# A change to a kernel

A Trainium2 kernel in Tile. Each change is traced through the code before it is run; then its result is given, and at the end why.

## The inputs

From the reference program:

~~~python
D_MODEL = 2048
BATCH = 1
SEQ = 256
DEPTH = 1
CHUNK = 64
N_MIXERS = 2
N_RWKV = (DEPTH + N_MIXERS - 1) // N_MIXERS
N_MAMBA = DEPTH // N_MIXERS
RWKV_HEAD = 64
RWKV_HEADS = D_MODEL // RWKV_HEAD
LORA_DECAY = 96
LORA_ICLR = 96
LORA_VALUE = 64
LORA_GATE = 256
GN_EPS = 64e-5
SSM_INNER = 2 * D_MODEL
SSM_HEAD = 64
SSM_HEADS = SSM_INNER // SSM_HEAD
SSM_GROUPS = 8
SSM_HPG = SSM_HEADS // SSM_GROUPS
SSM_STATE = 128
SSM_CONV = 4
SSM_BC = SSM_GROUPS * SSM_STATE
SSM_CONV_DIM = SSM_INNER + 2 * SSM_BC
SSM_PROJ = SSM_INNER + SSM_CONV_DIM + SSM_HEADS
FFN_HIDDEN = 5504
FFN_CONV = 3
RMS_EPS = 1e-6
N_MOD = 6
ATTN_WIDTH = D_MODEL // 2
HEAD_DIM = 64
N_Q_HEADS = ATTN_WIDTH // HEAD_DIM
N_KV_HEADS = 2
GROUP = N_Q_HEADS // N_KV_HEADS
KV_WIDTH = N_KV_HEADS * HEAD_DIM
WINDOW = 128
BLOCK = 128
RNN_WIDTH = D_MODEL - ATTN_WIDTH
RNN_HEAD_DIM = 128
N_RNN_HEADS = RNN_WIDTH // RNN_HEAD_DIM
MIX_WIDTH = ATTN_WIDTH + RNN_WIDTH
D_FF = 4 * D_MODEL
EPS = 1e-6
def setup_inputs(seed=0):
    out = dict(first_inputs(seed))
    for name, value in second_inputs(seed + 1).items():
        if name != "x":
            out[name + "_2"] = value
    return out
def setup_inputs(seed=0):
    import zlib
    import numpy as np
    out = dict(_drawn_inputs(seed))
    spreads = {}
    factors = {'rwkv_w1': 3.418,
     'rwkv_w2': 3.391,
     'rwkv_a0': 2.79,
     'rwkv_ln_b': 8.0,
     'ffn_conv_b': 8.0,
     'rnn_lb_logits_2': 8.0,
     'rnn_norm_gain_2': 2.827,
     'attn_sinks_2': 2.728,
     'attn_out_gain_2': 3.177}
    for name, (base, spread) in spreads.items():
        noise = np.random.default_rng([zlib.crc32(name.encode()), seed]).standard_normal(out[name].shape)
        drawn = base * np.exp(spread * noise) if base else spread * noise
        out[name] = jnp.asarray(drawn.astype(out[name].dtype))
    for name, factor in factors.items():
        out[name] = (out[name] * factor).astype(out[name].dtype)
    return out
~~~

## The kernel

This version passes the check below. Parts that the changes do not touch are left out, as marked.

~~~python
from contextlib import ExitStack
import numpy as np
import concourse.bass as bass
import concourse.tile as tile
from concourse import mybir
from concourse._compat import with_exitstack
F32 = mybir.dt.float32
F32R = mybir.dt.float32r
BF16 = mybir.dt.bfloat16
U32 = mybir.dt.uint32
AF = mybir.ActivationFunctionType
ALU = mybir.AluOpType
AX = mybir.AxisListType
PSUM = bass.MemoryType.PSUM
DRAM = bass.MemoryType.DRAM
D = 2048
KD = D // 128
S = 256
NFF = 43
NUP = 64
EPS = 1e-6
GN_EPS = 64e-5
KAPPA = float(np.exp(-0.5))
LN2 = float(np.log(2.0))
R1 = 1040
HQ = 4 * R1
CQ = 2 * HQ
VEC = {}
# ... lines 29 to 38 left out
NVEC = _n
CST = {}
# ... lines 41 to 45 left out
NCST = _n
# ... lines 47 to 52 left out
SLOPE = [float(2.0 ** (-8.0 * i / 16)) for i in range(1, 17)]
# ... lines 54 to 56 left out
    def put(name, v):
        o, w = CST[name]
        a[:, o:o + w] = v
# ... lines 60 to 86 left out
class Kern:
    def __init__(self, ctx, tc, A, phases):
# ... lines 89 to 91 left out
        pool = lambda name, bufs=1, **kw: ctx.enter_context(tc.tile_pool(name=name, bufs=bufs, **kw))
# ... lines 93 to 97 left out
        self.cst = self.cp.tile([128, NCST], F32, name="cst")
        self.vec = self.cp.tile([128, NVEC], F32, name="vec")
        self.sm = self.cp.tile([128, 64], F32, name="sm")
# ... lines 101 to 103 left out
    def c(self, name):
        o, w = CST[name]
        return self.cst[:, o:o + w]
    def v(self, name, i=0, n=1):
        o, _ = VEC[name]
        return self.vec[:, o + i:o + i + n]
    def bank(self, i, shape=(128, 512), name="bk"):
        return self.ps.tile(list(shape), F32, tag=f"b{i}", name=f"{name}{i}")
    def wstart(self, items):
        self.witems = items
        self.wraw, self.wspl = {}, {}
        self.nraw = self.nspl = self.ncur = 0
        self.wb = {"raw": [], "spl": []}
        self.wlate = False
    def wgrow(self, pool, raw, spl):
        for n, k in (("raw", raw), ("spl", spl)):
            o = self.wb[n]
            self.wb[n] = [(pool, f"{n}{len(o) + i}") for i in range(k)] + o
    def wbuf(self, n, dt):
        self.wb[n].append(self.wb[n].pop(0))
        pool, tag = self.wb[n][-1]
        return [pool.tile([128, 1024], d, tag=tag + str(i), bufs=1, name=tag) for i, d in enumerate(dt)]
    def wdma(self):
        j = self.nraw
        if j >= len(self.witems):
            return
        ap, n = self.witems[j]
        t, = self.wbuf("raw", (F32,))
        self.nc.sync.dma_start(out=t[:, :n], in_=ap)
        self.wraw[j] = (t, n)
        self.nraw += 1
    def wsplit(self):
        j = self.nspl
        if j >= len(self.witems):
            return
        while self.nraw <= j:
            self.wdma()
        t, n = self.wraw.pop(j)
        hi, lo = self.wbuf("spl", (F32R, F32R))
        self.nc.scalar.copy(out=hi[:, :n], in_=t[:, :n])
        self.nc.vector.tensor_tensor(out=lo[:, :n], in0=t[:, :n], in1=hi[:, :n].bitcast(F32), op=ALU.subtract)
        self.wspl[j] = (hi, lo)
        self.nspl += 1
    def wahead(self):
        if self.wlate:
            while self.nraw < min(self.nspl + len(self.wb["raw"]), len(self.witems)):
                self.wdma()
        while self.nspl < min(self.ncur + len(self.wb["spl"]) - 1, len(self.witems)):
            self.wsplit()
        while not self.wlate and self.nraw < min(self.nspl + len(self.wb["raw"]), len(self.witems)):
            self.wdma()
    def wnext(self):
        j = self.ncur
        while self.nspl <= j:
            self.wsplit()
        self.ncur += 1
        self.wahead()
        return self.wspl.pop(j)
    def pump(self, n=1):
        for _ in range(n):
            if not self.side:
                return
            g = self.side.pop(0)
            try:
                next(g)
                self.side.append(g)
            except StopIteration:
                pass
    def drain(self):
        while self.side:
            self.pump()
    def flush(self):
        while self.deferred:
            self.deferred.pop(0)()
    def scratch(self):
        return self.hp.tile([128, 4 * D], F32, tag="hl", bufs=2, name="scratch")
    def feat(self, out, xhl, pump=0, every=4):
        nc = self.nc
        for half in range(2):
            hi, lo = self.wnext()
            for k in range(8):
                kc = half * 8 + k
                w = slice(k * 128, k * 128 + 128)
                nc.tensor.matmul(out, lhsT=hi[:, w], rhs=xhl[:, 0, kc, :], start=(kc == 0), stop=False)
                nc.tensor.matmul(out, lhsT=hi[:, w], rhs=xhl[:, 1, kc, :], start=False, stop=False)
                nc.tensor.matmul(out, lhsT=lo[:, w], rhs=xhl[:, 0, kc, :], start=False, stop=(kc == KD - 1))
                if k == 3:
                    self.flush()
                if pump and kc % every == every - 1:
                    self.pump(pump)
    def hilo(self, hi, lo, src, dve_hi=False):
        nc = self.nc
        if dve_hi:
            nc.vector.tensor_copy(out=hi, in_=src)
        else:
            nc.scalar.copy(out=hi, in_=src)
        nc.vector.tensor_tensor(out=lo, in0=src, in1=hi.bitcast(F32), op=ALU.subtract)
    def lnset(self):
        self.nc.scalar.preload_act_table_set("natural_log_exp_and_others")
    def rsqrt_(self, out, src, scale, bias):
        nc = self.nc
        self.lnset()
        nc.scalar.activation(out=out, in_=src, func=AF.Ln, scale=scale, bias=bias)
        nc.scalar.activation(out=out, in_=out, func=AF.Exp, scale=-0.5)
    def xpose(self, wk, tb, src, ssq, ncol, banks, evac):
        nc = self.nc
        rs = wk.tile([128, 1], F32, tag="rs", bufs=2, name="rs")
        nc.vector.tensor_reduce(out=rs, in_=ssq, axis=AX.X, op=ALU.add)
        self.rsqrt_(rs, rs, 1.0 / ncol, self.eps)
        dg = wk.tile([128, 128], F32, tag="dg", bufs=2, name="dg")
        nc.vector.tensor_scalar(out=dg, in0=self.c("ident"), scalar1=rs, scalar2=None, op0=ALU.mult)
        for j in range(ncol // 512):
            pt = self.bank(banks[j % len(banks)], (128, 4, 128), "xp")
# ... lines 217 to 220 left out
    def ssq_(self, wk, src, out):
        j = wk.tile([128, 512], F32, tag="junk", bufs=1, name="junk")
        self.nc.scalar.activation(out=j, in_=src, func=AF.Square, accum_out=out)
    def prep_evac(self, wk, tb, hl, gain, shift):
        nc = self.nc
        t0 = slice(tb * 128, tb * 128 + 128)
        def evac(j, pt, kc0=0):
            if shift is None:
                for i in range(4):
                    kc = j * 4 + i
                    hi = hl[:, 0, kc0 + kc, t0]
                    nc.scalar.activation(out=hi, in_=pt[:, i, :], func=AF.Copy, scale=gain(kc))
                    nc.vector.scalar_tensor_tensor(out=hl[:, 1, kc0 + kc, t0], in0=pt[:, i, :], scalar=gain(kc),
                                                   in1=hi.bitcast(F32), op0=ALU.mult, op1=ALU.subtract)
            else:
                h = wk.tile([128, 4, 128], F32, tag="hb", bufs=2, name="hb")
                for i in range(4):
# ... lines 238 to 241 left out
                    else:
                        nc.scalar.activation(out=h[:, i, :], in_=pt[:, i, :], func=AF.Identity, scale=gain(kc),
                                             bias=shift(kc))
                self.hilo(hl[:, 0, j * 4:j * 4 + 4, t0], hl[:, 1, j * 4:j * 4 + 4, t0], h[:])
        return evac
    def tok_mm(self, acc, hi, lo, shl, kc, tbs, first, last, cols):
        nc = self.nc
        for tb in tbs:
            t0 = slice(tb * 128, tb * 128 + 128)
            for i, ci in enumerate(cols):
                o = acc[tb, ci]
                w = slice(i * 512, i * 512 + 512)
                nc.tensor.matmul(o, lhsT=shl[0][:, t0], rhs=hi[:, w], start=first, stop=False)
                nc.tensor.matmul(o, lhsT=shl[0][:, t0], rhs=lo[:, w], start=False, stop=False)
                nc.tensor.matmul(o, lhsT=shl[1][:, t0], rhs=hi[:, w], start=False, stop=last)
    def epilogue(self, wk, tb, acc, G, xt, then):
        nc = self.nc
        ss = wk.tile([128, 4], F32, tag="ess", bufs=2, name="ess")
        for cb in range(4):
            self.ssq_(wk, acc[tb, cb][:], ss[:, cb:cb + 1])
        rs = wk.tile([128, 1], F32, tag="rs", bufs=2, name="rs")
        nc.vector.tensor_reduce(out=rs, in_=ss, axis=AX.X, op=ALU.add)
        self.rsqrt_(rs, rs, 1.0 / D, self.eps)
        for cb in range(4):
            w = slice(cb * 512, cb * 512 + 512)
            z = wk.tile([128, 512], F32, tag="z", bufs=2, name="z")
# ... lines 268 to 271 left out
    def ada_start(self, groups, new, ahead):
        self.aitems = [(g, i) for g in groups for i in range(8)]
        self.anew, self.aready = new, []
        for _ in range(ahead):
            self.aload()
    def aload(self):
        if self.aitems:
            g, i = self.aitems.pop(0)
            t = self.anew()
            self.nc.sync.dma_start(out=t, in_=self.A["ada"][g, i])
            self.aready.append(t)
    def ada_group(self, acc, ps, rows, share):
        nc = self.nc
        fresh = True
        if not rows:
            nc.tensor.matmul(ps, lhsT=self.zb[:], rhs=self.zb[:, 0:4], start=True, stop=False)
        pstart = rows
        for i in range(8):
            t = self.aready.pop(0)
            for e in range(2):
                kc = 2 * i + e
                sk = self.s[:, kc:kc + 1]
                w = slice(e * 512, e * 512 + 512)
                if share(kc):
                    if rows:
                        nc.tensor.matmul(ps, lhsT=sk.broadcast_to([128, 128]), rhs=t[:, w], start=pstart, stop=False)
                        pstart = False
                    else:
                        for j in range(4):
                            o = e * 512 + j * 128
                            nc.tensor.matmul(ps[:, j:j + 1], lhsT=t[:, o:o + 128], rhs=sk, start=False, stop=False)
                elif fresh:
                    nc.vector.tensor_scalar(out=acc, in0=t[:, w], scalar1=sk, scalar2=None, op0=ALU.mult)
                    fresh = False
                else:
                    nc.vector.scalar_tensor_tensor(out=acc, in0=t[:, w], scalar=sk, in1=acc, op0=ALU.mult, op1=ALU.add)
            self.aload()
            yield
        one = self.c("ones")
        if rows:
            nc.tensor.matmul(ps, lhsT=one, rhs=acc, start=pstart, stop=False)
        else:
            for j in range(4):
                nc.tensor.matmul(ps[:, j:j + 1], lhsT=acc[:, j * 128:j * 128 + 128], rhs=one[:, 0:1], start=False,
                                 stop=(j == 3))
    def ada_gate(self, wk, row, G, acc, banks, share):
        nc = self.nc
        nc.gpsimd.dma_start(out=G, in_=self.A["rows"][row + 2, :].partition_broadcast(128))
        for cb in range(4):
            w = slice(cb * 512, cb * 512 + 512)
            bt = wk.tile([2, 512], F32, tag="btrow", bufs=1, name="btrow")
            nc.sync.dma_start(out=bt[:], in_=self.A["rows"][row:row + 2, w])
            p = self.bank(banks[cb % len(banks)], (128, 512), "gr")
            yield from self.ada_group(acc, p[:], True, share)
            nc.tensor.matmul(p[:], lhsT=self.c("ones")[0:2, :], rhs=bt[:], start=False, stop=True)
            nc.vector.tensor_tensor(out=G[:, w], in0=p[:], in1=G[:, w], op=ALU.mult)
            yield
    def ada_cols(self, acc, banks, share):
        nc = self.nc
        for out, b, t in ((self.Bf, "b_shf", "t_shf"), (self.Af, "b_scf", "t_scf")):
            nc.vector.tensor_tensor(out=out[:], in0=self.v(b, 0, 16), in1=self.v(t, 0, 16), op=ALU.add)
            for q in range(4):
                p = self.bank(banks[q % len(banks)], (128, 4), "ac")
                yield from self.ada_group(acc, p[:], False, share)
                o = out[:, q * 4:q * 4 + 4]
                nc.vector.tensor_tensor(out=o, in0=p[:], in1=o, op=ALU.add)
                yield
        nc.vector.scalar_tensor_tensor(out=self.Af[:], in0=self.Af[:], scalar=1.0, in1=self.v("nffn", 0, 16),
                                       op0=ALU.add, op1=ALU.mult)
    def views(self, s, o, n, k):
        i = [0]
        def get():
            i[0] += 1
            q = o + (i[0] - 1) % k * n
            return s[:, q:q + n]
        return get
    def run(self):
# ... lines 349 to 359 left out
        items = []
        feat = lambda w: [(w[:, 0:1024], 1024), (w[:, 1024:2048], 1024)]
        if "rwkv" in ph:
            for k in range(16):
                items += [(A["w_r"][k, :, 0:1024], 1024), (A["w_r"][k, :, 1024:1792], 768)]
            for i in (14, 15):
                items += feat(A["w_rkv"][0, i])
            for i in range(4):
                items += feat(A["lora1"][i])
            for g in range(8):
                for m in (1, 2):
                    items += feat(A["w_rkv"][m, 2 * g]) + feat(A["w_rkv"][m, 2 * g + 1])
                items.append((A["lora2"][g], 1024))
            for p in range(2):
                items += [(A["w_o"][k * 128:k * 128 + 128, p * 1024:p * 1024 + 1024], 1024) for k in range(16)]
        tokw = lambda w, k: [(w[k * 128:k * 128 + 128, p * 1024:p * 1024 + 1024], 1024) for p in range(2)]
        if "ffn" in ph:
            for i in range(NFF):
                items += feat(A["ffn_in"][i]) + feat(A["ffn_in"][i + NFF])
            for k in range(NFF):
                items += tokw(A["ffn_out"], k)
        if "mix" in ph:
# ... lines 382 to 385 left out
            for i in order:
                items += feat(A["w_in2"][i])
            for p in range(2):
                items += [(A["w_out2"][k * 128:k * 128 + 128, p * 1024:p * 1024 + 1024], 1024) for k in range(16)]
        if "mlp" in ph:
            for i in range(NUP):
                items += feat(A["w_up"][i])
            for k in range(NUP):
                items += tokw(A["w_down"], k)
# ... lines 395 to 397 left out
        self.zb = self.cp.tile([128, 128], BF16, name="zb")
        nc.vector.memset(self.zb[:], 0.0)
        self.Am, self.Bm = (self.cp.tile([128, 16], F32, name=n) for n in ("Am", "Bm"))
        self.Af, self.Bf = (self.cp.tile([128, 16], F32, name=n) for n in ("Af", "Bf"))
        self.hl = None
        if "rwkv" in ph:
            self.rwkv()
        self.ps = self.ctx.enter_context(tc.tile_pool(name="ps", bufs=1, space=PSUM))
        self.wgrow(self.ctx.enter_context(tc.tile_pool(name="w2", bufs=1)), 1, 0)
        if "rwkv" not in ph:
            self.xt = self.rp.tile([128, 2, D], F32, tag="r", name="xt")
            nc.sync.dma_start(out=self.xt[:], in_=A["x"].rearrange("(b p) d -> p b d", p=128))
            nc.scalar.preload_act_table_set("natural_log_exp_and_others")
            with tc.tile_pool(name="pre", bufs=1) as wk:
                gain, shift = None, None
                if "ffn" in ph:
                    sc = self.scratch()
                    self.ada_start(range(12, 20), self.views(sc, 2 * D, 1024, 4), 4)
                    for _ in self.ada_cols(sc[:, 0:512], [0], lambda kc: kc % 2):
                        pass
                    gain, shift = self.gain_ffn()
                elif "mix" in ph:
# ... lines 420 to 422 left out
                self.hl = self.hp.tile([128, 2, KD, S], F32R, tag="hl", bufs=2, name="hl")
                for tb in range(2):
                    ss = wk.tile([128, 4], F32, tag="ess", bufs=2, name="ess")
# ... lines 426 to 435 left out
    def gain_ffn(self):
        return (lambda kc: self.Af[:, kc:kc + 1]), (lambda kc: self.Bf[:, kc:kc + 1])
    def finish(self, wk, acc, G, gain, shift, banks=((0, 1, 2, 3), (4, 5, 6, 7))):
        nc = self.nc
        if gain is None:
            hl = None
            for tb in range(2):
                def then(cb, tb=tb):
                    nc.sync.dma_start(out=self.A["out"][tb * 128:tb * 128 + 128, cb * 512:cb * 512 + 512],
                                      in_=self.xt[:, tb, cb * 512:cb * 512 + 512])
                self.epilogue(wk, tb, acc, G, self.xt, then)
            return
        hl = self.hp.tile([128, 2, KD, S], F32R, tag="hl", bufs=2, name="hl")
        for tb in range(2):
            ss = wk.tile([128, 4], F32, tag="ess2", bufs=2, name="ess2")
            def then(cb, tb=tb, ss=ss):
                self.ssq_(wk, self.xt[:, tb, cb * 512:cb * 512 + 512], ss[:, cb:cb + 1])
# ... lines 453 to 455 left out
        self.hl = hl
    def rwkv(self):
        nc, A, tc = self.nc, self.A, self.tc
        with ExitStack() as top:
            hidp = top.enter_context(tc.tile_pool(name="hid", bufs=1))
            self.hid = hidp.tile([128, 4, 2, S], F32R, name="hid")
            with tc.tile_pool(name="hpool", bufs=1) as hp, tc.tile_pool(name="pss", bufs=1, space=PSUM) as self.ps:
                hx = hp.tile([128, KD, S + 1], F32, name="hx")
                self.h, self.hs = hx[:, :, 1:S + 1], hx[:, :, 0:S]
                nc.vector.memset(hx[:, :, 0:1], 0.0)
                self.dx = hp.tile([128, KD, S], F32, name="dx")
                with tc.tile_pool(name="st", bufs=1) as self.wk:
                    xr, xw = self.start()
                with tc.tile_pool(name="m0", bufs=1) as self.wk:
                    self.mixes(xr, xw)
            with ExitStack() as st:
                self.ps = top.enter_context(tc.tile_pool(name="psr", bufs=1, space=PSUM))
                self.scan_pools(st)
                self.jit()
                self.finish_stream("s1", "s2")
            with tc.tile_pool(name="ep", bufs=1) as wk:
                self.wo_tail(wk)
    def newx(self, pool, tag, bufs):
        return pool.tile([128, 2, KD, S], F32R, tag=tag, bufs=bufs, name="mx")
    def mix2(self, n, hl, g):
        nc = self.nc
        t = self.wk.tile([128, 2, S], F32, tag="mt", bufs=2, name="mt")
        for i in range(2):
            kc = g * 2 + i
            nc.vector.scalar_tensor_tensor(out=t[:, i, :], in0=self.dx[:, kc, :], scalar=self.v("mu", n * 16 + kc),
                                           in1=self.h[:, kc, :], op0=ALU.mult, op1=ALU.add)
        self.hilo(hl[:, 0, g * 2:g * 2 + 2, :], hl[:, 1, g * 2:g * 2 + 2, :], t[:])
    def start(self):
        nc, A, wk = self.nc, self.A, self.wk
        h, dx = self.h, self.dx
        x0 = self.rp.tile([128, 2, D], F32, tag="r", name="x0")
        for tb in range(2):
            nc.sync.dma_start(out=x0[:, tb, :], in_=A["x"][tb * 128:tb * 128 + 128, :])
        self.ada_start(range(8), lambda: wk.tile([128, 1024], F32, tag="ada", bufs=6, name="ada")[:], 6)
        acc = wk.tile([128, 2, 512], F32, name="acc")
        bt = wk.tile([128, 2, 16], F32, name="bt")
        nc.vector.tensor_tensor(out=bt[:, 0, :], in0=self.v("b_shm", 0, 16), in1=self.v("t_shm", 0, 16), op=ALU.add)
        nc.vector.scalar_tensor_tensor(out=bt[:, 1, :], in0=self.v("b_scm", 0, 16), scalar=1.0,
                                       in1=self.v("t_scm", 0, 16), op0=ALU.add, op1=ALU.add)
        nc.scalar.preload_act_table_set("natural_log_exp_and_others")
        for tb in range(2):
            ss = wk.tile([128, 4], F32, tag="ess", bufs=2, name="ess")
            for cb in range(4):
                self.ssq_(wk, x0[:, tb, cb * 512:cb * 512 + 512], ss[:, cb:cb + 1])
            def evac(j, pt, tb=tb):
                nc.scalar.copy(out=h[:, j * 4:j * 4 + 4, tb * 128:128 + tb * 128], in_=pt[:])
            self.xpose(wk, tb, x0[:, tb, :], ss[:], D, [0, 1, 2, 3], evac)
        self.wahead()
        self.wlate = True
        xr, xw = self.newx(self.hp, "hl", 2), self.newx(self.hp, "hl", 2)
        cols = self.bank(7, (128, 8, 2, 2), "ac")
        rb = [self.bank(i, (128, 2, S), "r") for i in range(7)]
        for b in rb:
            nc.tensor.matmul(b[:].rearrange("p a b -> p (a b)"), lhsT=self.zb[:],
                             rhs=self.zb[:].unsqueeze(1).broadcast_to([128, 4, 128]), start=True, stop=False)
        def products(g):
            for kc in (2 * g, 2 * g + 1):
                for o, n in ((0, 8), (8, 6)):
                    hi, lo = self.wnext()
                    for q in range(n):
                        ft = o + q
                        w = slice(q * 128, q * 128 + 128)
                        out = rb[ft // 2][:, ft % 2, :]
                        e = kc == KD - 1 and ft % 2 == 1
                        nc.tensor.matmul(out, lhsT=hi[:, w], rhs=xr[:, 0, kc, :], start=False, stop=False)
                        nc.tensor.matmul(out, lhsT=hi[:, w], rhs=xr[:, 1, kc, :], start=False, stop=False)
                        nc.tensor.matmul(out, lhsT=lo[:, w], rhs=xr[:, 0, kc, :], start=False, stop=e)
                        if q % 5 == 4:
                            yield
        def prep(g):
            ab = wk.tile([128, 2, 2], F32, tag="ab", bufs=2, name="ab")
            w = slice(2 * g, 2 * g + 2)
            nc.vector.tensor_tensor(out=ab, in0=cols[:, g], in1=bt[:, :, w], op=ALU.add)
            nc.vector.tensor_tensor(out=ab[:, 1, :], in0=ab[:, 1, :], in1=self.v("nmix", 2 * g, 2), op=ALU.mult)
            for i in range(2):
                nc.scalar.activation(out=h[:, 2 * g + i, :], in_=h[:, 2 * g + i, :], func=AF.Identity,
                                     scale=ab[:, 1, i:i + 1], bias=ab[:, 0, i:i + 1])
            nc.vector.tensor_tensor(out=dx[:, w, :], in0=self.hs[:, w, :], in1=h[:, w, :], op=ALU.subtract)
            self.mix2(0, xr, g)
        pr = iter(())
        for g in range(8):
            for i, _ in enumerate(self.ada_group(acc[:, g % 2, :], cols[:, g].rearrange("p a b -> p (a b)"), False,
                                                 lambda kc: kc % 4 == 3)):
                if i > 1:
                    next(pr, None)
                if i == 3 and g:
                    self.mix2(3, xw, g - 1)
            for _ in pr:
                pass
            prep(g)
            pr = products(g)
        self.wlate = False
        self.mix2(3, xw, 7)
        for _ in pr:
            pass
        rr = self.r = self.rp.tile([128, KD, S], F32, tag="r", name="r")
        for i, b in enumerate(rb):
            self.deferred.append(lambda i=i, b=b: nc.scalar.copy(out=rr[:, 2 * i:2 * i + 2, :], in_=b[:]))
        return xr, xw
    def mixes(self, xr, xw):
        nc, wk, hid = self.nc, self.wk, self.hid
        def mix(n, hl):
            for g in range(8):
                self.mix2(n, hl, g)
                if g % 2:
                    yield
        xa = self.newx(wk, "mx0", 1)
        self.side = [mix(4, xa)]
        for ft in (14, 15):
            p = self.bank(7, (128, S), "r")
            self.feat(p[:], xr, pump=1, every=8)
            self.deferred.append(lambda p=p, ft=ft: nc.scalar.copy(out=self.r[:, ft, :], in_=p[:]))
        self.flush()
        xg = self.newx(self.hp, "hl", 2)
        self.side.append(mix(5, xg))
        def lora(i, x, func, scale):
            p = self.bank(i % 3, (128, S), "l")
            self.feat(p[:], x, pump=1, every=4)
            t = wk.tile([128, S], F32, tag="lt", bufs=2, name="lt")
            nc.scalar.activation(out=t, in_=p[:], func=AF.Tanh, scale=scale) if func else nc.scalar.copy(out=t, in_=p[:])
            if scale == 0.5:
                nc.vector.tensor_scalar(out=t, in0=t, scalar1=0.5, scalar2=0.5, op0=ALU.mult, op1=ALU.add)
            self.hilo(hid[:, i, 0, :], hid[:, i, 1, :], t)
        lora(0, xw, True, 1.0)
        xk = self.newx(self.hp, "hl", 2)
        lora(1, xa, False, 1.0)
        self.drain()
        self.side.append(mix(1, xk))
        lora(2, xg, True, 0.5)
        lora(3, xg, True, 0.5)
        xv = self.newx(self.hp, "hl", 2)
        self.side.append(mix(2, xv))
        self.drain()
        nc.scalar.preload_act_table_set("natural_log_exp_and_others")
        self.xk, self.xv = xk, xv
    def scan_pools(self, st):
        tc, nc = self.tc, self.nc
        self.sp = st.enter_context(tc.tile_pool(name="sc", bufs=1))
        z = self.T([64, 8, 64], "y")
        nc.vector.memset(z[:], 0.0)
        self.img = {}
        for i in range(2):
            for n in "PT":
                t = self.img[n, i] = self.dr.tile([1, 8 * CQ], F32, name=f"img{n}{i}")
                for hd in range(2):
                    nc.sync.dma_start(out=self.rows(t, hd), in_=z[:])
        self.Ep = self.T([128, 8, 65], "Ep")
        nc.vector.memset(self.Ep[:, :, 0:1], 1.0)
        self.half = self.T([128, 3, 16], "half")
        for i, n in enumerate(("w0", "a0", "k_a")):
            nc.vector.tensor_scalar(out=self.half[:, i, :], in0=self.v(n, 0, 16), scalar1=0.5, scalar2=None,
                                    op0=ALU.mult)
    def rows(self, t, hd):
        return bass.AP(tensor=t[:].tensor, offset=t[:].offset + hd * HQ, ap=[[64, 64], [CQ, 8], [1, 64]])
    def blocks(self, t):
        return bass.AP(tensor=t[:].tensor, offset=t[:].offset, ap=[[R1, 64], [64, 16], [1, 16]])
    def T(self, shape, tag, bufs=1):
        return self.sp.tile(list(shape), F32, tag=tag, bufs=bufs, name=tag)
    def misc(self, shape, name="mi"):
        i = self.miscb[self.nmisc % len(self.miscb)]
        self.nmisc += 1
        return self.bank(i, shape, name)
    def step(self, name, now=True):
        g = self.strm.get(name)
        if g is None:
            return False
        if not now and self.rest.get(name, 0) > 0:
            self.rest[name] -= 1
            return True
        try:
            self.rest[name] = (next(g) or 1) - 1
            return True
        except StopIteration:
            self.strm[name] = None
            return False
    def finish_stream(self, *names):
        while any([self.step(n) for n in names]):
            pass
    def jit(self):
        nc = self.nc
# ... lines 641 to 645 left out
        def nextbank(name):
            nonlocal nb
            nb += 1
            return self.bank((nb - 1) % 3, (128, 2, S), name)
        for g in range(8):
            f = self.gr[g] = {}
            j = 0
            def pump():
                nonlocal j
                self.step(("s2", "s1")[j % 2], False)
                j += 1
            for n, x in (("k", self.xk), ("v", self.xv)):
                p = nextbank("p" + n)
                for i in range(2):
                    self.feat_p(p[:, i, :], x, pump)
                def ev(n=n, p=p, f=f):
                    t = f[n] = self.T([128, 2, S], n)
                    nc.scalar.copy(out=t, in_=p[:])
                self.deferred.append(ev)
            hi, lo = self.wnext()
            for n, cols in (("w", (0,)), ("a", (1,)), ("g", (2, 3))):
                p = nextbank("z" + n)
                for i in range(2):
                    for m, ci in enumerate(cols):
                        w = slice((ci * 2 + i) * 128, (ci * 2 + i) * 128 + 128)
                        h = self.hid[:, ci]
                        e = m == len(cols) - 1
                        nc.tensor.matmul(p[:, i, :], lhsT=hi[:, w], rhs=h[:, 0, :], start=(m == 0), stop=False)
                        nc.tensor.matmul(p[:, i, :], lhsT=hi[:, w], rhs=h[:, 1, :], start=False, stop=False)
                        nc.tensor.matmul(p[:, i, :], lhsT=lo[:, w], rhs=h[:, 0, :], start=False, stop=e)
                self.flush()
                def ev(n=n, p=p, f=f, g=g):
                    t = f[n] = self.T([128, 2, S], "z" + n, 2 if n == "g" else 1)
                    if n == "g":
                        nc.scalar.copy(out=t, in_=p[:])
                        return
                    for i in range(2):
                        q = 0 if n == "w" else 1
                        nc.scalar.activation(out=t[:, i, :], in_=p[:, i, :], func=AF.Tanh, scale=0.5,
                                             bias=self.half[:, q, 2 * g + i:2 * g + i + 1])
                self.deferred.append(ev)
            self.finish_stream("s1", "s2")
            if g > 0:
# ... lines 689 to 691 left out
        self.wo(0)
    def feat_p(self, out, xhl, pump):
        nc = self.nc
        for half in range(2):
            hi, lo = self.wnext()
            for k in range(8):
# ... lines 698 to 702 left out
                if kc == 2:
                    self.flush()
                pump()
    def s1(self, g):
        nc, f = self.nc, self.gr[g]
        T = self.T
# ... lines 709 to 720 left out
        C = T([128, 2, S], "C")
# ... lines 722 to 728 left out
        rn = C
        nc.vector.tensor_scalar(out=rn, in0=p[:], scalar1=1e-24, scalar2=None, op0=ALU.max)
        self.lnset()
        nc.scalar.activation(out=rn, in_=rn, func=AF.Ln, scale=65536.0)
# ... lines 733 to 741 left out
        LA = f["LA"] = T([128, 8, 128], "LA", 2)
        LB = f["LB"] = T([128, 8, 128], "LB", 2)
# ... lines 744 to 746 left out
        nc.vector.scalar_tensor_tensor(out=LA[:, :, 0:64], in0=c8(kkr[:]), scalar=-2.0, in1=Ep[:, :, 0:64],
                                       op0=ALU.mult, op1=ALU.mult)
        nc.scalar.copy(out=LB[64:128], in_=LA[64:128])
        ecl = f["ecl"] = T([128, 8], "ecl", 2)
        nc.scalar.copy(out=ecl, in_=Ep[:, :, 64])
        yield 2
        nc.vector.scalar_tensor_tensor(out=kb[:, :, 0:64], in0=c8(ta[:]), scalar=1.0, in1=c8(kkr[:]), op0=ALU.add,
# ... lines 754 to 767 left out
        for i in range(2):
            for hd, L in ((0, LA), (1, LB)):
# ... lines 770 to 776 left out
                mb = lambda s, w: mk[s, w].unsqueeze(1).broadcast_to([64, 4, w.stop - w.start])
                nc.scalar.copy(out=Aa[hs, cs, :], in_=p[0:64, :, 0:64])
                nc.vector.tensor_tensor(out=Aq[hs, cs, :], in0=p[0:64, :, 64:128], in1=mb(slice(0, 64), slice(64, 128)),
                                        op=ALU.mult)
# ... lines 781 to 787 left out
        au = self.dr.tile([1, 8 * CQ], F32, tag="au", bufs=2, name="au")
# ... lines 789 to 791 left out
        G = T([64, 16, 16], "G")
        nc.sync.dma_start(out=G[:], in_=self.blocks(au))
        yield 2
        P = T([64, 16, 16], "PG")
# ... lines 796 to 811 left out
        for n, src in both:
            d = f[n] = T([128, 8, 64], n + "m", 2 if n == "P" else 1)
            for hd in range(2):
                nc.sync.dma_start(out=d[hd * 64:hd * 64 + 64], in_=self.rows(self.img[n, g % 2], hd))
        while self.chain < g - 1:
            assert self.step("s2")
        kA = f["kA"] = T([128, 8, 64], "kA")
        kB = f["kB"] = T([128, 8, 64], "kB")
        for i in range(2):
            cs = slice(i * 4, i * 4 + 4)
            p = self.misc((128, 4, 128))
            for c in range(4):
                nc.tensor.transpose(p[:, c, :], kb[:, i * 4 + c, :], self.c("ident"))
            nc.scalar.copy(out=kA[:, cs, :], in_=p[:, :, 0:64])
            nc.scalar.copy(out=kB[0:64, cs, :], in_=p[64:128, :, 64:128])
            nc.scalar.copy(out=kB[64:128, cs, :], in_=p[0:64, :, 64:128])
            yield
        p = self.misc((128, 2, 2, 128))
# ... lines 830 to 832 left out
        VA = f["VA"] = T([128, 2, 4, 64], "VA")
        VB = f["VB"] = T([128, 2, 4, 64], "VB")
        nc.gpsimd.memset(VA[0:64, :, 0, :], 0.0)
        nc.gpsimd.memset(VB[64:128, :, 0, :], 0.0)
        for o in range(2):
            src = slice(o * 64, o * 64 + 64)
            nc.scalar.copy(out=VA[64:128, :, o::2, :], in_=p[src, :, :, 0:64])
            nc.scalar.copy(out=VB[0:64, :, o::2, :], in_=p[src, :, :, 64:128])
        yield
    def per_head(self, out, lhsT, rhs):
        for c in range(8):
            for hd in range(2):
                h = slice(hd * 64, hd * 64 + 64)
                self.nc.tensor.matmul(out[h, c, :], lhsT=lhsT[h, c, :], rhs=rhs[h, c, :], start=True, stop=True)
    def s2(self, g):
# ... lines 848 to 850 left out
        for lev in ("lev16", "lev32"):
            p = self.misc((128, 8, 64))
            self.per_head(p, Aa, Tt)
            Y = self.T([128, 8, 64], "Y")
# ... lines 855 to 857 left out
            if lev == "lev16":
                pt = self.misc((128, 8, 64))
                self.per_head(pt, P, Y)
                nc.vector.tensor_tensor(out=Tt, in0=pt[:], in1=Tt, op=ALU.add)
            pp = self.misc((128, 8, 64))
            self.per_head(pp, Y, P)
            nc.vector.tensor_tensor(out=P, in0=pp[:], in1=P, op=ALU.add)
            yield 2
        Aq, ecl = f["Aq"], f["ecl"]
        HD = ((slice(0, 64), f["LA"], f["VA"], f["kA"]), (slice(64, 128), f["LB"], f["VB"], f["kB"]))
# ... lines 868 to 871 left out
        for c in range(4):
            ch = self.ps.tile([128, 2, 512], F32, tag="b67", name="ch")
# ... lines 874 to 877 left out
            U = self.T([128, 2, 64], "U", 2)
            nc.scalar.copy(out=U, in_=ch[:, :, 0:64])
            yield
            for i in range(2):
                for h, L, V, k in HD:
                    nc.tensor.matmul(ch[h, i, 64:128], lhsT=P[h, i * 4 + c, :], rhs=U[h, i, :], start=True, stop=True)
            for i in range(2):
                for h, L, V, k in HD:
                    nc.tensor.matmul(yT[h, i, c, :], lhsT=V[:, i, c, :], rhs=L[:, i * 4 + c, 64:128], start=False,
                                     stop=False)
                    if c and c < 3:
                        nc.tensor.matmul(ch[h, i, 128:192], lhsT=id_[h, h], rhs=V[h, i, c, :], start=True, stop=False)
            for h, L, V, k in HD:
                nc.scalar.copy(out=V[h, :, c, :], in_=ch[h, :, 64:128])
            yield
            for i in range(2):
# ... lines 894 to 910 left out
        nc.scalar.copy(out=y, in_=yT[:].rearrange("p f c t -> p f (c t)"))
# ... lines 912 to 916 left out
        nc.scalar.copy(out=y, in_=p[:])
# ... lines 918 to 931 left out
    def wo(self, p):
        nc = self.nc
        if p == 0:
            self.miscb = [4]
            self.acc = {}
            self.yhl = self.hp.tile([128, 2, KD, S], F32R, tag="hl", bufs=2, name="yhl")
# ... lines 938 to 940 left out
        else:
            q = self.ps.tile([128, 2, 512], F32, tag="b67", name="wo67")
# ... lines 943 to 945 left out
        acc, yhl = self.acc, self.yhl
        for kc in range(KD):
# ... lines 948 to 965 left out
    def wo_tail(self, wk):
        nc, A = self.nc, self.A
        self.xt = self.rp.tile([128, 2, D], F32, tag="r", name="xt")
        nc.gpsimd.dma_start(out=self.xt[:], in_=A["x"].rearrange("(b p) d -> p b d", p=128))
        sc = self.scratch()
        G = sc[:, 0:D]
        self.ada_start(range(8, 20 if "ffn" in self.phases else 12), self.views(sc, 3 * D, 1024, 2), 2)
        share = lambda kc: kc % 2
        for _ in self.ada_gate(wk, 0, G, sc[:, D:D + 512], [4, 5], share):
# ... lines 975 to 982 left out
    def tok_all(self, wk, nk, src, splits=3):
        acc = {(tb, cb): self.bank(tb * 4 + cb, (128, 512), "ta") for tb in range(2) for cb in range(4)}
        sp = {}
        def split(kc):
            t = sp[kc] = wk.tile([128, 2, S], F32R, tag="shl", bufs=splits, name="shl")
            self.hilo(t[:, 0, :], t[:, 1, :], src(kc))
        for kc in range(nk):
# ... lines 990 to 1004 left out
    def ffn(self):
        nc, tc = self.nc, self.tc
        hl = self.hl
        sc = self.scratch()
        G = sc[:, 0:D]
        with tc.tile_pool(name="ff", bufs=1) as gp:
            g = gp.tile([128, NFF, S], F32, name="g")
            with tc.tile_pool(name="fw", bufs=1) as wk:
                self.ada_start(range(20, 24), self.views(sc, 2 * D, 1024, 4), 4)
                self.side = [self.ada_gate(wk, 3, G, sc[:, D:D + 512], [6, 7], lambda kc: False)]
                def conv(p, i):
                    y = wk.tile([128, S], F32, tag="y", bufs=3, name="y")
                    cw = lambda j: self.v("cw", j * 86 + i)
                    nc.scalar.activation(out=y, in_=p[:], func=AF.Identity, scale=cw(2), bias=self.v("cb", i))
                    for j in (1, 0):
                        d = 2 - j
                        nc.vector.scalar_tensor_tensor(out=y[:, d:], in0=p[:, 0:S - d], scalar=cw(j), in1=y[:, d:],
                                                       op0=ALU.mult, op1=ALU.add)
                    return y
                gate = {}
                def ev_gate(p, i):
                    y = conv(p, i)
                    nc.scalar.activation(out=y, in_=y, func=AF.Silu)
                    gate[i] = y
                def ev_val(p, i):
                    y = conv(p, i + NFF)
                    nc.vector.tensor_tensor(out=g[:, i, :], in0=gate.pop(i), in1=y, op=ALU.mult)
# ... lines 1032 to 1038 left out
            with tc.tile_pool(name="fe", bufs=1) as wk:
# ... lines 1040 to 1042 left out
    def mix(self):
        nc, tc, A = self.nc, self.tc, self.A
        hl = self.hl
        with tc.tile_pool(name="mx", bufs=1) as wk:
            self.wk = wk
            c2 = wk.tile([128, NCST2], F32, name="c2")
            nc.sync.dma_start(out=c2[:], in_=A["cst2"])
            self.c2 = lambda n: c2[:, CST2[n][0]:CST2[n][0] + CST2[n][1]]
            G = wk.tile([128, D], F32, name="G2")
            nc.gpsimd.dma_start(out=G[:], in_=A["rows"][6, :].partition_broadcast(128))
            self.mhl = self.hp.tile([128, 2, KD, S], F32R, tag="hl", bufs=2, name="mhl")
            lb = wk.tile([128, 40], F32, name="lb")
# ... lines 1055 to 1067 left out
            self.nsink = wk.tile([128, 16], F32, name="nsink")
            nc.vector.tensor_scalar(out=self.nsink[:], in0=self.v("sink", 0, 16), scalar1=-1.0, scalar2=None,
                                    op0=ALU.mult)
            self.otok = wk.tile([128, 2, 1024], F32, name="otok")
# ... lines 1072 to 1117 left out
        for _ in range(2):
# ... lines 1119 to 1131 left out
    def M(self, shape, tag, bufs=1):
        return self.wk.tile(list(shape), F32, tag=tag, bufs=bufs, name=tag)
# ... lines 1134 to 1177 left out
    def misc2(self, shape):
        return self.misc(shape)
    def _avt(self):
        nc = self.nc
        p = self.misc((128, 2, 128))
        for b in range(2):
            nc.tensor.transpose(p[:, b, :], self.va[:, b * 128:b * 128 + 128], self.c("ident"))
        self.vt = self.M([128, 2, 128], "vt")
        nc.scalar.copy(out=self.vt, in_=p[:])
        yield
# ... lines 1188 to 1216 left out
        nc.scalar.copy(out=t, in_=p[:])
# ... lines 1218 to 1228 left out
    def _attn_out(self):
        for tb in range(2):
            ss = self.M([128, 2], "ass", 2)
            for i in range(2):
                self.ssq_(self.wk, self.otok[:, tb, i * 512:i * 512 + 512], ss[:, i:i + 1])
            yield
            self.xpose(self.wk, tb, self.otok[:, tb, :], ss[:], 1024, self.miscb,
                       self.prep_evac(self.wk, tb, self.mhl, lambda kc: self.v("attng", kc), None))
            yield
        self.adone = 8
    def _hgrn(self, h, d):
        nc = self.nc
        QF0, f, v, gate = d[0], d[1], d[2], d[3]
        KB = self.M([128, S], "KB")
        nc.vector.tensor_scalar(out=KB, in0=f, scalar1=-1.0, scalar2=1.0, op0=ALU.mult, op1=ALU.add)
        QF = self.M([128, S], "QF")
# ... lines 1245 to 1250 left out
        nc.scalar.copy(out=vt, in_=p[:])
# ... lines 1252 to 1296 left out
        nc.scalar.copy(out=o, in_=pf)
# ... lines 1298 to 1307 left out
    def mlp(self):
        nc, tc, A = self.nc, self.tc, self.A
        hl = self.hl
        sc = self.scratch()
        G = sc[:, 0:D]
        nc.gpsimd.dma_start(out=G, in_=A["rows"][7, :].partition_broadcast(128))
        with tc.tile_pool(name="up", bufs=1) as up:
            u = up.tile([128, NUP, S], F32, name="u")
            def ev(p, i):
                nc.scalar.activation(out=u[:, i, :], in_=p[:], func=AF.Relu)
                nc.vector.tensor_tensor(out=u[:, i, :], in0=u[:, i, :], in1=u[:, i, :], op=ALU.mult)
# ... lines 1319 to 1323 left out
            with tc.tile_pool(name="me", bufs=1) as wk:
                acc = self.tok_all(wk, NUP, lambda kc: u[:, kc, :])
                self.finish(wk, acc, G, None, None)
def layout(I):
    f = lambda n: np.asarray(I[n], np.float32) if np.asarray(I[n]).dtype != np.float32 else np.asarray(I[n])
    col = lambda v: np.ascontiguousarray(np.asarray(v).reshape(-1, 128).T)
    def feat(w):
        k, n = w.shape
        return np.ascontiguousarray(w.reshape(k // 128, 128, n // 128, 128).transpose(2, 1, 0, 3).reshape(n // 128, 128, k))
    def padc(w, n):
        return np.concatenate([w, np.zeros((w.shape[0], n - w.shape[1]), np.float32)], axis=1)
    def padr(w, n):
        return np.concatenate([w, np.zeros((n - w.shape[0], w.shape[1]), np.float32)], axis=0)
# ... lines 1337 to 1379 left out
def rwkv_hgrn_kernel(ctx: ExitStack, tc: tile.TileContext, A, phases=("rwkv", "ffn", "mix", "mlp")):
    with tc.manual_schedule():
        Kern(ctx, tc, A, phases).run()
def kernel(**inputs):
    import concourse.bacc as bacc
    from concourse.bass_utils import run_bass_kernel_spmd
    arrays = {f"in_{n}": a for n, a in layout(inputs).items()}
    nc = bacc.Bacc("TRN2", target_bir_lowering=False, num_devices=1)
    A = {n[3:]: nc.dram_tensor(n, a.shape, mybir.dt.from_np(a.dtype), kind="ExternalInput").ap()
         for n, a in arrays.items()}
    A["out"] = nc.dram_tensor("out", (S, D), F32, kind="ExternalOutput").ap()
    with tile.TileContext(nc) as tc:
        rwkv_hgrn_kernel(tc, A)
    r = run_bass_kernel_spmd(nc, [arrays], core_ids=[0])
    return r.results[0]["out"].reshape(1, S, D)
~~~

## The check

Each version is built for the chip and then run in the instruction-level simulator with its race detector on. The run must end, and the outputs must be finite and agree with the reference within bounds. A version can fail by a data race, a semaphore race, a deadlock, NaN or inf, wrong values, a read of memory that it has not written, or a refusal by the build. The simulator fills memory that was never written with NaN and refuses most reads of bytes that still belong to an earlier tile. Tile gives a tile its slot at its first write; tiles of one tag take their slots in the order in which the code first writes them, while other ready work may be reordered; a deadlock over slots is found when the kernel is built. The race detector takes semaphore waits and drains, with what follows from them, as order. Queue order serves between TensorE's matmuls and transposes, except in the row-tile case below; on another engine it does not order a compute instruction's write after an earlier compute instruction's read, whatever the distance. It also counts as data races, when nothing orders them, two engines on one PSUM bank and 32-partition quadrant, reads included; two matmuls from different row tiles of one tiling mode into one bank and quadrant; and two Pool instructions in which different Q7 cores both read or both write the same 16 partitions, the cores being counted from each operand's start partition. A wait on an engine's compute instruction covers its earlier compute instructions. Most reads of SBUF or PSUM bytes last written under another tensor's name are refused, padding included.

## Change 1, to the kernel above

~~~diff
--- before.py
+++ after.py
@@ -484,7 +484,10 @@
             kc = g * 2 + i
             nc.vector.scalar_tensor_tensor(out=t[:, i, :], in0=self.dx[:, kc, :], scalar=self.v("mu", n * 16 + kc),
                                            in1=self.h[:, kc, :], op0=ALU.mult, op1=ALU.add)
-        self.hilo(hl[:, 0, g * 2:g * 2 + 2, :], hl[:, 1, g * 2:g * 2 + 2, :], t[:])
+        hi = hl[:, 0, g * 2:g * 2 + 2, :]
+        nc.scalar.copy(out=hi, in_=t[:])
+        yield
+        nc.vector.tensor_tensor(out=hl[:, 1, g * 2:g * 2 + 2, :], in0=t[:], in1=hi.bitcast(F32), op=ALU.subtract)
     def start(self):
         nc, A, wk = self.nc, self.A, self.wk
         h, dx = self.h, self.dx
@@ -535,24 +538,32 @@
             for i in range(2):
                 nc.scalar.activation(out=h[:, 2 * g + i, :], in_=h[:, 2 * g + i, :], func=AF.Identity,
                                      scale=ab[:, 1, i:i + 1], bias=ab[:, 0, i:i + 1])
+            yield
             nc.vector.tensor_tensor(out=dx[:, w, :], in0=self.hs[:, w, :], in1=h[:, w, :], op=ALU.subtract)
-            self.mix2(0, xr, g)
-        pr = iter(())
+            yield from self.mix2(0, xr, g)
+            yield
+            todo.append(products(g))
+            yield from self.mix2(3, xw, g)
+        todo = []
+        def product():
+            while todo:
+                try:
+                    next(todo[0])
+                    return
+                except StopIteration:
+                    todo.pop(0)
+        pp = iter(())
         for g in range(8):
-            for i, _ in enumerate(self.ada_group(acc[:, g % 2, :], cols[:, g].rearrange("p a b -> p (a b)"), False,
-                                                 lambda kc: kc % 4 == 3)):
-                if i > 1:
-                    next(pr, None)
-                if i == 3 and g:
-                    self.mix2(3, xw, g - 1)
-            for _ in pr:
-                pass
-            prep(g)
-            pr = products(g)
+            for _ in self.ada_group(acc[:, g % 2, :], cols[:, g].rearrange("p a b -> p (a b)"), False,
+                                    lambda kc: kc % 4 == 3):
+                next(pp, None)
+                product()
+            pp = prep(g)
         self.wlate = False
-        self.mix2(3, xw, 7)
-        for _ in pr:
-            pass
+        for _ in pp:
+            product()
+        while todo:
+            product()
         rr = self.r = self.rp.tile([128, KD, S], F32, tag="r", name="r")
         for i, b in enumerate(rb):
             self.deferred.append(lambda i=i, b=b: nc.scalar.copy(out=rr[:, 2 * i:2 * i + 2, :], in_=b[:]))
@@ -561,21 +572,20 @@
         nc, wk, hid = self.nc, self.wk, self.hid
         def mix(n, hl):
             for g in range(8):
-                self.mix2(n, hl, g)
-                if g % 2:
-                    yield
+                yield from self.mix2(n, hl, g)
         xa = self.newx(wk, "mx0", 1)
         self.side = [mix(4, xa)]
         for ft in (14, 15):
             p = self.bank(7, (128, S), "r")
-            self.feat(p[:], xr, pump=1, every=8)
+            self.feat(p[:], xr, pump=1, every=2)
             self.deferred.append(lambda p=p, ft=ft: nc.scalar.copy(out=self.r[:, ft, :], in_=p[:]))
         self.flush()
+        self.drain()
         xg = self.newx(self.hp, "hl", 2)
         self.side.append(mix(5, xg))
         def lora(i, x, func, scale):
             p = self.bank(i % 3, (128, S), "l")
-            self.feat(p[:], x, pump=1, every=4)
+            self.feat(p[:], x, pump=1, every=1)
             t = wk.tile([128, S], F32, tag="lt", bufs=2, name="lt")
             nc.scalar.activation(out=t, in_=p[:], func=AF.Tanh, scale=scale) if func else nc.scalar.copy(out=t, in_=p[:])
             if scale == 0.5:
~~~

### Trace

1. The diff, hunk by hunk.
 - `mix2` becomes a generator. `hilo` is unrolled into an ACT copy to hi, one `yield`, then a DVE subtract to lo. Tag `mt` (bufs=2) is now held across the yield.
 - `prep` becomes a generator. It yields after the `h` activations and again before `todo.append(products(g))`, and it takes over `mix2(3, xw, g)`. It touches `cols` (bank 7), `ab`, `h`, `dx`, `xr`, `xw`.
 - The group loop of `start` advances `pp` and `product()` once per `ada_group` yield, and a new tail follows it. It touches banks 0–6 (`rb`), bank 7 and the weight rings.
 - `mix` delegates to `mix2`. `feat` in `mixes` pumps with every=2 (was 8), a `self.drain()` is added, and `lora` pumps with every=1 (was 4). Tags `hl`, `mx0`, `mt`.

2. Is any call of `mix2` left that builds the generator and never runs it? The printed calls are `yield from self.mix2(0, xr, g)`, `yield from self.mix2(3, xw, g)` and `yield from self.mix2(n, hl, g)`. The old direct calls, including `mix2(3, xw, 7)`, are removed. All remaining calls are driven if `prep` and `mix` are driven to their ends, which steps 3, 4 and 8 count.

3. Does `prep(g)` finish inside group g+1? `ada_group` yields 8 times, so `next(pp, None)` runs 8 times.
 - Trip i=0: `ab` and the activations, yield.
 - i=1: `dx`, the mix2(0) multiply-add and hi copy, yield.
 - i=2: lo of `xr`, yield.
 - i=3: `todo.append`, the mix2(3) multiply-add and hi copy, yield.
 - i=4: lo of `xw`, end.
 Five of eight are needed. For g=0 `pp` is `iter(())` and `todo` is empty. For g=7 the tail `for _ in pp: product()` runs `prep(7)` to its end, including the last lo of `xw`. All 16 chunks of `xr` and `xw` get hi and lo.

4. Are products lost or emitted ahead of their operand? `products(g)` yields once per weight item (q=4 for n=8, q=4 for n=6), 2 chunks × 2 items = 4 yields and five calls.
 - In group 1, `product()` runs after `next(pp)`, so i=3 makes the first call; i=4, 5, 6 make three more; i=7 hits StopIteration after the last matmul and pops. The queue is empty at the end of each of groups 1 to 7.
 - The append stands after `yield from self.mix2(0, xr, g)`, so both halves of `xr` for chunks 2g and 2g+1 are already written.
 - `products(7)` is drained by `while todo: product()`.
 The order of kc is unchanged, and `e = kc == KD - 1 and ft % 2 == 1` still falls in the last pass. `todo` is a closure variable assigned before the first `next(pp)` on a real `prep`.

5. Bank 7: the first matmul of group g+1 now precedes the read of `cols[:, g]`. That matmul is `nc.tensor.matmul(ps, lhsT=self.zb[:], rhs=self.zb[:, 0:4], start=True, stop=False)` on `cols[:, g+1]`, four other columns of the bank. Is the sum of group g destroyed? The Trainium skill's PSUM page says such a start clears bits over the bank and that bytes not written keep their data, readable by VectorE. Group g took its last matmul, `stop=(j == 3)`, before `pp = prep(g)`, so it needs its bits no more. Values are intact.

6. Can that DVE read collide with PE in bank 7? Both accesses are to the one tile `cols`, and same-bank accesses of two engines within one tile are serialized by Tile. Trip i=0 of group g+1 emits its zeroing matmuls, then the read; kc=3 comes at i=1 and its matmul is ordered after the read. Reading beside an open group also occurs in `s2`, where `ch[h, i, 128:192]` is opened with `stop=False` before `ch[h, :, 64:128]` is copied out. PE does not need `prep(g)` for the matmuls that the read waits for, so there is no cycle either.

7. Weight rings: can a tile of `wnext` be overwritten while a paused `products` still uses it? `product()` advances only `todo[0]`, so no second consumer calls `wnext` during the pause. With j the current item, `wahead` splits up to index j + len(spl) − 1, one short of the ring slot of j. The slot taken belongs to item j−1, whose matmuls are already emitted. `wlate` only swaps the order of DMAs and splits within the same limits. The ring length is set in left-out lines, but the relation does not depend on it. Closed.

8. `mixes`, pump counts. Each `mix` now has 8 yields, 9 calls.
 - every=2: kc = 1, 3, …, 15, 8 pumps in `ft=14`; the ninth falls at kc=1 of `ft=15` and emits the last lo of `xa`. The new `drain` finds nothing.
 - every=1: `kc % 1 == 0` always, 16 pumps. `lora(0, xw)` finishes mix(5, xg). `lora(1, xa)` reads a complete `xa`. `lora(2, xg)` reads a complete `xg` and finishes mix(1, xk). `xv` is finished by the closing `drain`.
 Only one mix is ever in the list. No reader precedes its writes.

9. Slots of tag `hl` (two): `xr`, `xw`, then `xg`, `xk`, `xv`. `xg` is first written at kc=0 of `lora(0)`, after `ft=15` emitted the last read of `xr`. `xk` is first written in `lora(2)`, after `lora(0)` read `xw`. `xv` comes after `lora(3)`, the last reader of `xg`. Each old tile's accessors are emitted before the new first write.

10. A sharper deadlock question: the tile of `ft=15` reuses bank 7 while the copy of `ft=14` is deferred to the flush at k=3. PE waits there for an ACT copy that is emitted later. Does a newly pumped instruction put something ahead of that copy that needs the stalled PE? Before the flush only the pump at kc=1 runs, and step 8 shows it emits one DVE subtract, whose inputs are `t` and hi of `xa`. The weight splits at the start of the half need slots read by `ft=14`. None needs `ft=15`. The copy can go, and PE resumes. In `ft=14` the pump at kc=1 emits g=0's lo and g=1's multiply-add and hi copy, all without PE.

11. Tag `mt`: `t` lives over the yield. Within one `prep` the two mix2 runs are sequential, and `yield from` lets the next begin only after the lo subtract. At most one `t` is unfinished, against two slots. `self.wk` is read when the generator runs: all of `start`'s run before the `st` pool closes, and all of `mix`'s run in `m0`. Closed.

12. Operands. hi is F32R in SBUF written by ACT, then read through `hi.bitcast(F32)` by DVE, as `hilo` has them. The slices match: [128, 2, 256] for `t`, hi and lo. `h` is activated before the `dx` subtract on every trip. ACT to DVE to PE crossings carry Tile's semaphores, whatever the distance. No new tile adds space.

13. Weighed: no step ended in a fault. The riskiest new access is the DVE read of `cols[:, g]` after group g+1 has opened the bank; it closes on the finished `stop=(j == 3)` and on clearing that touches bits only, with Tile ordering the bank. Next is the bank 7 handover of step 10, closed by the single DVE pump before the flush. The forecast is that the version ends with the same values as before.

Verdict before the run: it passes the check (chance of passing: 91 in 100).

### Result

The version passed the check.

## Why change 1 passed

A near version read memory that it had not written, or went out of bounds:

~~~text
RuntimeError: Attempt to read data for sbuf tensor mx_1614 (id: 228) accessed memory that's potentially conflicting with
  - rs_131 (line 210, id: 29)
  - dg_136 (line 213, id: 30)
  - junk_169 (line 222, id: 35)
  - rs_171 (line 210, 
~~~

From that version to this one:

~~~diff
--- before.py
+++ after.py
@@ -578,12 +578,13 @@
         for ft in (14, 15):
             p = self.bank(7, (128, S), "r")
-            self.feat(p[:], xr, pump=1, every=8)
+            self.feat(p[:], xr, pump=1, every=2)
             self.deferred.append(lambda p=p, ft=ft: nc.scalar.copy(out=self.r[:, ft, :], in_=p[:]))
         self.flush()
+        self.drain()
         xg = self.newx(self.hp, "hl", 2)
         self.side.append(mix(5, xg))
         def lora(i, x, func, scale):
             p = self.bank(i % 3, (128, S), "l")
-            self.feat(p[:], x, pump=1, every=4)
+            self.feat(p[:], x, pump=1, every=1)
             t = wk.tile([128, S], F32, tag="lt", bufs=2, name="lt")
             nc.scalar.activation(out=t, in_=p[:], func=AF.Tanh, scale=scale) if func else nc.scalar.copy(out=t, in_=p[:])
~~~

The weak point is that `mix2` now yields inside each chunk, so `mix` needs nine calls where it needed four, and `lora(1, xa, False, 1.0)` reads all of `xa`. Every chunk must be emitted before that read. In this version `every=2` gives eight pumps in `ft=14`, and the ninth call comes at kc=1 of `ft=15`. The added `self.drain()` then finds an empty list; it would have finished `xa` alone too.

The near version has `every=8` and no drain. The two feats make four calls. `mix(5, xg)` then joins the list, and `lora(0, ...)` with `every=4` splits its four pumps evenly, leaving `xa` at six calls. Inside `lora(1)` `xa` gets two more, at kc=3 and kc=11. After eight calls hi of g=7 is written but its lo is not, so the kc=14 matmul on `xhl[:, 1, kc, :]` reads bytes of `xa` not yet written.

The message fits: an `mx` tile over `rs`, `dg` and `junk`, tiles of the closed `st` pool, which points to `xa`, the `mx` tile allocated in `m0`. The message does not name the read; by the count above it is this one. The deciding rule, from the task's check, is that most reads of bytes last written under another name are refused.

On a chip. No chip run of this version is shown, and a pass in the simulator leaves that open.

The trace in hindsight. Step 8 decided it: nine calls per `mix`, eight pumps in `ft=14`, the ninth at kc=1 of `ft=15`, and `xa` complete before `lora(1)`. These counts hold on recounting.

Step 10 is false where it says that in `ft=14` "the pump at kc=1 emits g=0's lo and g=1's multiply-add and hi copy". The generator has not been started there: the first pump emits g=0's multiply-add and hi copy, and g=0's lo comes at kc=3. Its conclusion stands, since neither needs PE.

Step 6 speaks of "its zeroing matmuls" at trip i=0; `ada_group` issues one such matmul per group, which leaves the order it argues unchanged.

Step 13 ranks the `cols` read as riskiest; the near run broke at the completeness of `xa`, which step 8 had closed. The pass settles the doubts on bank 7 for the simulator only; a deadlock over slots would have been found when the kernel was built. Step 7 left the ring length open and did not need it.

To carry over. When a helper pumped as a side generator gains yields, recount its calls against the pumps, shared round-robin among all listed generators, before the first reader of its output. Check that the last chunk's second half is emitted, or that a drain stands before that reader.
